# A change to a kernel

A Trainium2 kernel in Tile. Each change is traced through the code before it is run; then its result is given, and at the end why.

## The inputs

From the reference program:

~~~python
D_MODEL = 1024
BATCH = 1
SEQ = 512
DEPTH = 1
MLA_HEADS = 4
QK_NOPE_DIM = 64
QK_ROPE_DIM = 32
V_HEAD_DIM = 64
Q_RANK = D_MODEL // 4
KV_RANK = D_MODEL // 8
ROPE_BASE = 10000.0
Q_BLOCK = 128
SG_GROUPS = 4
SG_WIDTH = D_MODEL // 4
SG_CHUNK = 128
CONV_WIDTH = D_MODEL // 4
CONV_K = 3
POOL_WINDOWS = (2, 4, 8, 16)
POOL_WIDTH = D_MODEL // 4
POOL_GROUP = POOL_WIDTH // 4
N_BRANCH = 4
D_FF = 4 * D_MODEL
EPS = 1e-6
N_IN = Q_RANK + KV_RANK + QK_ROPE_DIM + 2 * SG_WIDTH + 3 * CONV_WIDTH + POOL_WIDTH + N_BRANCH * D_MODEL
kernel_name = 'hybrid_gated_mla_sgmlp_conv_pool_block'
_first_inputs = setup_inputs
_narrow_inputs = setup_inputs
~~~

The reference program's inputs, by name, type and shape:

~~~text
x: float32 [1, 512, 1024]
positions: int32 [1, 512]
norm_mix_pre: float32 [1, 1024]
w_in: float32 [1, 1024, 6048]
gate_b: float32 [1, 4096]
q_norm: float32 [1, 256]
w_uq: float32 [1, 256, 384]
kv_norm: float32 [1, 128]
w_ukv: float32 [1, 128, 512]
w_br_mla: float32 [1, 256, 1024]
sg_ln_g: float32 [1, 256]
sg_ln_b: float32 [1, 256]
sg_w: float32 [1, 4, 128, 128]
sg_b: float32 [1, 4, 128]
w_br_sg: float32 [1, 256, 1024]
conv_w: float32 [1, 3, 256]
w_br_conv: float32 [1, 256, 1024]
pool_w: float32 [1, 4, 64, 64]
pool_scale: float32 [1, 256]
w_br_pool: float32 [1, 256, 1024]
w_out: float32 [1, 1024, 1024]
norm_mix_post: float32 [1, 1024]
norm_ffn_pre: float32 [1, 1024]
w_ff1: float32 [1, 1024, 4096]
w_ff2: float32 [1, 4096, 1024]
norm_ffn_post: float32 [1, 1024]
~~~

## The kernel

This version passes the check below.

~~~python
import math
from contextlib import ExitStack
import numpy as np
import concourse.bass as bass
import concourse.tile as tile
from concourse import mybir
from concourse.masks import make_identity
F32 = mybir.dt.float32
F32R = mybir.dt.float32r
I32 = mybir.dt.int32
AF = mybir.ActivationFunctionType
ALU = mybir.AluOpType
AX = mybir.AxisListType
PSUM = bass.MemoryType.PSUM
P = 128
S = 512
NT = S // P
D = 1024
KD = D // P
H = 4
DN, DR, DV = 64, 32, 64
DQ = DN + DR
QR, KVR = 256, 128
NA = QR + KVR + DR
SGW = 256
DFF = 4096
NFF = DFF // P
EPS = 1e-6
WINDOWS = (2, 4, 8, 16)
WARM = 8
TWO_PI = 2.0 * math.pi
def _pieces(v, bits):
    out = []
    for b in bits:
        if b is None or v == 0.0:
            out.append(float(np.float32(v)))
            v = 0.0
            continue
        m, e = math.frexp(v)
        c = math.ldexp(round(math.ldexp(m, b)), e - b)
        out.append(c)
        v -= c
    return out
def _centred(v):
    return v - TWO_PI * round(v / TWO_PI)
_C0 = dict(gpre=KD, invf=16)
_C1 = dict(gateb=32, qn=2, kvn=1, convw=6, pscale=2, invw=2, invc=32, sgb=256, lng=256, lnb=256, sgw=512)
def _cols(spec):
    at, o = {}, 0
    for k, n in spec.items():
        at[k] = (o, o + n)
        o += n
    return at, o
C0, NC0 = _cols(_C0)
C1, NC1 = _cols(_C1)
def build(ctx, tc, d, out):
    nc = tc.nc
    DVE, POOL = nc.vector, nc.gpsimd
    class InOrder:
        def __init__(self, engine, on):
            self.engine, self.on = engine, on
        def __getattr__(self, name):
            op = getattr(self.engine, name)
            def issue(*a, **k):
                ins = op(*a, **k)
                if self.on:
                    tc.keep_in_program_order(ins)
                return ins
            return issue
    PE, ACT = InOrder(nc.tensor, True), InOrder(nc.scalar, False)
    def f(t):
        return t.bitcast(F32)
    const = ctx.enter_context(tc.tile_pool(name="const", bufs=1))
    wp = ctx.enter_context(tc.tile_pool(name="wp", bufs=1))
    def load(src, n=1024):
        raw = wp.tile([P, 1024], F32, tag="raw", name="raw", bufs=3)
        nc.sync.dma_start(raw[:, :n], src)
        return raw
    def split_w(raw, n=1024):
        hi = wp.tile([P, 1024], F32R, tag="wh", name="wh", bufs=5)
        lo = wp.tile([P, 1024], F32R, tag="wl", name="wl", bufs=5)
        ACT.copy(hi[:, :n], raw[:, :n])
        DVE.tensor_tensor(lo[:, :n], raw[:, :n], f(hi)[:, :n], ALU.subtract)
        return hi, lo
    def weights(src, n=1024):
        return split_w(load(src, n), n)
    def mm3(ps, lhs, rhs, start, stop):
        PE.matmul(ps, lhs[0], rhs[0], start=start, stop=False)
        PE.matmul(ps, lhs[0], rhs[1], start=False, stop=False)
        PE.matmul(ps, lhs[1], rhs[0], start=False, stop=stop)
    def sl(pair, *ix):
        return pair[0][ix], pair[1][ix]
    def rsqrt(dst, src, n):
        POOL.tensor_tensor(dst, src, nhalf[:, :n], ALU.pow)
    c0 = const.tile([P, NC0], F32, name="c0")
    c1 = const.tile([P, NC1], F32, name="c1")
    pos = const.tile([P, NT], I32, name="pos")
    POOL.dma_start(pos, d["pos"])
    ident = const.tile([P, P], F32, name="ident")
    make_identity(nc, ident)
    ones = const.tile([P, P], F32, name="ones")
    POOL.memset(ones, 1.0)
    nhalf = const.tile([P, 8], F32, name="nhalf")
    POOL.memset(nhalf, -0.5)
    warm = const.tile([P, P], F32, name="warm")
    DVE.memset(warm, 0.0)
    act0 = const.tile([P, 1], F32, name="act0")
    ACT.copy(act0, warm[:, :1])
    mask = const.tile([P, P], F32, name="mask")
    POOL.memset(mask, 0.0)
    POOL.affine_select(out=mask, in_=mask, compare_op=ALU.is_ge, fill=-3.0e38, base=0,
                       pattern=[[-1, P]], channel_multiplier=1)
    def k0(n):
        return c0[:, C0[n][0]:C0[n][1]]
    def k1(n):
        return c1[:, C1[n][0]:C1[n][1]]
    s1 = ctx.enter_context(ExitStack())
    zp = s1.enter_context(tc.tile_pool(name="zp", bufs=1))
    outs = s1.enter_context(tc.tile_pool(name="outs", bufs=1))
    gp = s1.enter_context(tc.tile_pool(name="gp", bufs=1))
    mm = ctx.enter_context(tc.tile_pool(name="mm", bufs=8, space=PSUM))
    def bank(name):
        return mm.tile([P, 512], F32, tag="mm", name=name)
    ps = bank("warm")
    for _ in range(WARM):
        PE.matmul(ps[:, :P], warm, warm, start=True, stop=True)
    zh = zp.tile([P, KD, S], F32R, name="zh")
    zl = zp.tile([P, KD, S], F32R, name="zl")
    z = (zh, zl)
    rbc = zp.tile([P, S], F32, name="rbc")
    rx = zp.tile([P, NT], F32, name="rx")
    cs = zp.tile([P, 2, NT, 16], F32, name="cs")
    def halves(name):
        return [outs.tile([P, 2, S], F32R, name=f"{name}{c}") for c in "hl"]
    aT, bT, cT, dT = halves("a"), halves("b"), halves("c"), halves("d")
    s2 = ExitStack()
    st = s2.enter_context(tc.tile_pool(name="st", bufs=1, reuse_waits="tile"))
    groups = ((0, 1), (1, 2), (2, 4), (4, 6), (6, 8))
    xts, was = [], []
    for a, b in groups:
        xt = st.tile([P, 2, S], F32, tag="xT", name="xT", bufs=4)
        if a == 0:
            nc.sync.dma_start(xt[:, 0, :S // 2], d["xT"][:, 0, :S // 2])
            nc.sync.dma_start(c0, d["c0"])
        else:
            nc.sync.dma_start(xt[:, :b - a, :], d["xT"][:, a:b, :])
        xts.append(xt)
        wa = st.tile([P, 2, NA], F32, tag="wA", name="wA", bufs=3)
        nc.sync.dma_start(wa[:, :b - a, :], d["wA"][:, a:b, :])
        was.append(wa)
        if a == 0:
            nc.sync.dma_start(xt[:, 0, S // 2:], d["xT"][:, 0, S // 2:])
    wv = [load(d["wV"][i]) for i in range(2)]
    wah = st.tile([P, KD, NA], F32R, name="wah")
    wal = st.tile([P, KD, NA], F32R, name="wal")
    cos, sin = cs[:, 0], cs[:, 1]
    def rope_tables():
        n2, n1 = 2.0 ** 22, 2.0 ** 11
        c_a, c_b, c_c = _pieces(TWO_PI, (12, 12, None))
        ph = _pieces(_centred(n2), (11, 11, None))
        th = _pieces(_centred(n1), (11, 11, None))
        def small(name, dt=F32):
            return st.tile([P, NT, 16], dt, name=name)
        posf = st.tile([P, NT], F32, name="posf")
        DVE.tensor_copy(posf, pos)
        ang, ii = small("ang"), small("ii", I32)
        kn, km, kk_, sres, lres = small("kn"), small("km"), small("kk"), small("sres"), small("lres")
        DVE.tensor_tensor(ang, posf.unsqueeze(2).broadcast_to([P, NT, 16]),
                          k0("invf").unsqueeze(1).broadcast_to([P, NT, 16]), ALU.mult)
        def rint(dst, src, scale):
            DVE.tensor_scalar(ii, src, scale, None, ALU.mult)
            DVE.tensor_copy(dst, ii)
        def fma(dst, a, c, b):
            DVE.scalar_tensor_tensor(dst, a, c, b, ALU.mult, ALU.add)
        rint(kn, ang, 1.0 / n2)
        fma(ang, kn, -n2, ang)
        rint(km, ang, 1.0 / n1)
        fma(lres, km, -n1, ang)
        DVE.tensor_scalar(sres, km, th[0], None, ALU.mult)
        fma(sres, kn, ph[0], sres)
        rint(kk_, sres, 1.0 / TWO_PI)
        fma(sres, kk_, -c_a, sres)
        fma(sres, kk_, -c_b, sres)
        fma(sres, km, th[1], sres)
        fma(sres, kn, ph[1], sres)
        fma(sres, kk_, -c_c, sres)
        fma(sres, km, th[2], sres)
        fma(sres, kn, ph[2], sres)
        rint(kk_, lres, 1.0 / TWO_PI)
        fma(lres, kk_, -c_a, lres)
        fma(lres, kk_, -c_b, lres)
        fma(lres, kk_, -c_c, lres)
        DVE.tensor_tensor(sres, sres, lres, ALU.add)
        rint(kk_, sres, 1.0 / TWO_PI)
        fma(sres, kk_, -c_a, sres)
        fma(sres, kk_, -c_b, sres)
        fma(sres, kk_, -c_c, sres)
        top = 3.1415925
        DVE.tensor_scalar(sres, sres, top, -top, ALU.min, ALU.max)
        DVE.scalar_tensor_tensor(lres, sres, -1.0, sres, ALU.mult, ALU.max)
        DVE.tensor_scalar(lres, lres, -1.0, 0.5 * math.pi, ALU.mult, ALU.add)
        return lres, sres
    psA = [bank("psA") for _ in range(NT)]
    for (a, b), xt, wa in zip(groups, xts, was):
        if a == 1:
            angles = rope_tables()
        for k in range(a, b):
            g = k0("gpre")[:, k:k + 1]
            if k == 0:
                DVE.tensor_copy(wah[:, k, :], wa[:, k - a, :])
            for c in (slice(0, S // 2), slice(S // 2, S)) if k == 0 else (slice(0, S),):
                ACT.activation(zh[:, k, c], xt[:, k - a, c], AF.Copy, scale=g)
                ins = DVE.scalar_tensor_tensor(zl[:, k, c], xt[:, k - a, c], g, f(zh)[:, k, c], ALU.mult, ALU.subtract)
                if k == 0:
                    tc.keep_in_program_order(ins)
            if k:
                ACT.copy(wah[:, k, :], wa[:, k - a, :])
            DVE.tensor_tensor(wal[:, k, :], wa[:, k - a, :], f(wah)[:, k, :], ALU.subtract)
            for i, (zz, ww) in enumerate(((zh, wah), (zl, wah), (zh, wal))):
                for t in range(NT):
                    PE.matmul(psA[t][:, :NA], zz[:, k, t * P:(t + 1) * P], ww[:, k, :],
                              start=k == 0 and i == 0, stop=k == KD - 1 and i == 2)
    wv = [split_w(w) for w in wv]
    ssx = st.tile([P, NT], F32, name="ssx")
    for t in range(NT):
        xk = st.tile([P, D], F32, tag="xk", name="xk", bufs=3)
        nc.sync.dma_start(xk, d["x"][t * P:(t + 1) * P, :])
        ACT.activation(xk, xk, AF.Square, accum_out=ssx[:, t:t + 1])
    ACT.on = True
    ACT.activation(cos, angles[0], AF.Sin)
    ACT.activation(sin, angles[1], AF.Sin)
    DVE.tensor_scalar(ssx, ssx, 1.0 / D, EPS, ALU.mult, ALU.add)
    rsqrt(rx, ssx, NT)
    dg = gp.tile([P, S], F32, tag="g", name="dg", bufs=6)
    for t in range(NT):
        DVE.tensor_scalar(dg[:, t * P:(t + 1) * P], ident, rx[:, t:t + 1], None, ALU.mult)
    nc.sync.dma_start(c1, d["c1"])
    s2.close()
    s3 = ExitStack()
    sp = s3.enter_context(tc.tile_pool(name="sp", bufs=1, reuse_waits="tile"))
    bp = s3.enter_context(tc.tile_pool(name="bp", bufs=1, reuse_waits="tile"))
    def split(dst, j, src):
        ACT.copy(dst[0][:, j, :], src)
        DVE.tensor_tensor(dst[1][:, j, :], src, f(dst[0])[:, j, :], ALU.subtract)
    ahead = {}
    def feature_block(name, i):
        w = ahead.pop((name, i), None) or weights(d[name][i])
        ps = bank("fb")
        for k in range(KD):
            mm3(ps, sl(w, slice(None), slice(k * P, (k + 1) * P)), sl(z, slice(None), k, slice(None)), k == 0, k == KD - 1)
        return ps
    def branches():
        gv = bp.tile([P, NT, SGW], F32, name="gv")
        mv = bp.tile([P, NT, 2], F32, name="mv")
        rv = bp.tile([P, NT], F32, name="rv")
        wsg = bp.tile([P, 4, P], F32, name="wsg")
        wpo = bp.tile([P, 2, P], F32, name="wpo")
        for t in range(NT):
            ps = bank("sgv")
            for k in range(KD):
                mm3(ps[:, :SGW], sl(z, slice(None), k, slice(t * P, (t + 1) * P)),
                    sl(wv[k // 4], slice(None), slice((k % 4) * SGW, (k % 4 + 1) * SGW)), k == 0, k == KD - 1)
            ACT.activation(gv[:, t, :], ps[:, :SGW], AF.Gelu_apprx_tanh, scale=rx[:, t:t + 1])
            bs = bp.tile([P, 6], F32, tag="bs", name="bs", bufs=2)
            DVE.bn_stats(bs, gv[:, t, :])
            DVE.bn_aggr(mv[:, t, :], bs)
            yield
        POOL.affine_select(out=wsg, in_=k1("sgw").rearrange("p (g t) -> p g t", g=4), compare_op=ALU.is_ge,
                           fill=0.0, base=0, pattern=[[0, 4], [1, P]], channel_multiplier=-1)
        POOL.memset(wpo, 0.0)
        for g in range(4):
            o = (g % 2) * 64
            nc.sync.dma_start(wpo[o:o + 64, g // 2, o:o + 64], d["wpool"][g])
        def scaled(dst, i):
            DVE.tensor_tensor(dst, feature_block("wF", i), rbc, ALU.mult)
        def tmp(name, n=S):
            return bp.tile([P, 528], F32, tag=name, name=name)[:, :n]
        us_ = []
        for j in range(2):
            u = bp.tile([P, S], F32, tag="po", name="gu", bufs=2)
            scaled(u, j)
            ACT.activation(u, u, AF.Gelu_apprx_tanh)
            us_.append(u)
            yield
            if j:
                continue
            DVE.tensor_scalar(rv, mv[:, :, 1], EPS, None, ALU.add)
            rsqrt(rv, rv, NT)
            for t in range(NT):
                DVE.tensor_scalar(gv[:, t, :], gv[:, t, :], mv[:, t, 0:1], rv[:, t:t + 1], ALU.subtract, ALU.mult)
                DVE.tensor_tensor(gv[:, t, :], gv[:, t, :], k1("lng"), ALU.mult)
                DVE.tensor_tensor(gv[:, t, :], gv[:, t, :], k1("lnb"), ALU.add)
        for j in range(2):
            ps = bank("sg")
            for n in range(NT):
                for gg in range(2):
                    g = 2 * j + gg
                    PE.matmul(ps[gg * 64:(gg + 1) * 64, n * P:(n + 1) * P], gv[:, n, g * 64:(g + 1) * 64], wsg[:, g, :],
                              start=True, stop=True)
            s = tmp("s")
            DVE.tensor_tensor(s.rearrange("p (n t) -> p n t", n=NT), ps.rearrange("p (n t) -> p n t", n=NT),
                              k1("sgb")[:, j * P:(j + 1) * P].unsqueeze(1).broadcast_to([P, NT, P]), ALU.add)
            DVE.tensor_tensor(s, us_[j], s, ALU.mult)
            split(bT, j, s)
        def mix(j, po):
            ps = bank("pm")
            PE.matmul(ps, wpo[:, j, :], po, start=True, stop=True)
            sc = k1("pscale")[:, j:j + 1]
            ACT.activation(dT[0][:, j, :], ps, AF.Copy, scale=sc)
            DVE.scalar_tensor_tensor(dT[1][:, j, :], ps, sc, f(dT[0])[:, j, :], ALU.mult, ALU.subtract)
        pooled = []
        for j in range(2):
            pp = tmp("zc", S + 16)
            POOL.memset(pp[:, :16], 0.0)
            scaled(pp[:, 16:], 8 + j)
            src, sums, w = pp, [], 1
            while w < WINDOWS[2 * j + 1]:
                dst = tmp(("u", "s")[len(sums) % 2], S + 16)
                a = 2 * w - 1
                DVE.tensor_tensor(dst[:, a:], src[:, a:], src[:, a - w:S + 16 - w], ALU.add)
                sums.append(dst)
                src, w = dst, 2 * w
            po = bp.tile([P, S], F32, tag="po", name="po", bufs=2)
            for gg in range(2):
                r = slice(gg * 64, (gg + 1) * 64)
                sw = sums[-2 + gg]
                DVE.scalar_tensor_tensor(po[r], sw[r, 16:], k1("invw")[r, j:j + 1], pp[r, 16:], ALU.mult, ALU.subtract)
                DVE.tensor_tensor(po[r, :16], sw[r, 16:32], k1("invc")[r, j * 16:(j + 1) * 16], ALU.mult)
                DVE.tensor_tensor(po[r, :16], po[r, :16], pp[r, 16:32], ALU.subtract)
            pooled.append(po)
            yield
        cw = k1("convw")
        for j in range(2):
            zc = tmp("zc", S + 2)
            xin, y = tmp("u"), tmp("s")
            POOL.memset(zc[:, :2], 0.0)
            scaled(xin, 2 + 3 * j)
            mix(j, pooled[j])
            yield
            scaled(zc[:, 2:], 3 + 3 * j)
            DVE.tensor_tensor(zc[:, 2:], zc[:, 2:], xin, ALU.mult)
            DVE.tensor_scalar(y, zc[:, 0:S], cw[:, j * 3:j * 3 + 1], None, ALU.mult)
            for k in (1, 2):
                DVE.scalar_tensor_tensor(y, zc[:, k:k + S], cw[:, j * 3 + k:j * 3 + k + 1], y, ALU.mult, ALU.add)
            yield
            bg = tmp("u")
            scaled(bg, 4 + 3 * j)
            DVE.tensor_tensor(y, y, bg, ALU.mult)
            split(cT, j, y)
            yield
    def gate(b, i):
        ps = feature_block("wG", 4 * b + i)
        g = gp.tile([P, S], F32, tag="g", name="g", bufs=6)
        DVE.tensor_tensor(g, ps, rbc, ALU.mult)
        return g
    gates = []
    def merge(b):
        for i, g in enumerate(gates):
            ACT.activation(g, g, AF.Sigmoid, bias=k1("gateb")[:, i * 8 + b:i * 8 + b + 1])
        w = weights(d["wB"][b])
        prev = None
        for i, br in ((1, bT), (2, cT), (3, dT), (0, aT)):
            g = gates[i]
            ps = bank("y")
            for k in range(2):
                mm3(ps, sl(w, slice(None), slice((2 * i + k) * P, (2 * i + k + 1) * P)),
                    sl(br, slice(None), k, slice(None)), k == 0, k == 1)
            DVE.tensor_tensor(g, g, ps, ALU.mult)
            if prev is not None:
                DVE.tensor_tensor(g, g, prev, ALU.add)
            prev = g
        ACT.copy(mh[:, b, :], prev)
        DVE.tensor_tensor(ml[:, b, :], prev, f(mh)[:, b, :], ALU.subtract)
        gates.clear()
    others = branches()
    done = object()
    def other():
        if next(others, done) is done and len(gates) < 4:
            gates.append(gate(0, len(gates)))
    s3a = ExitStack()
    ap_ = s3a.enter_context(tc.tile_pool(name="ap", bufs=1, reuse_waits="tile"))
    cA = ap_.tile([P, NT, NA], F32, name="cA")
    ssc = ap_.tile([P, 2, NT], F32, name="ssc")
    rc = ap_.tile([P, 2, NT], F32, name="rc")
    sq = ap_.tile([P, QR], F32, name="sq")
    for t in range(NT):
        ACT.activation(sq, psA[t][:, :QR], AF.Square, accum_out=ssc[:, 0, t:t + 1])
        ACT.activation(sq[:, :KVR], psA[t][:, QR:QR + KVR], AF.Square, accum_out=ssc[:, 1, t:t + 1])
    ahead["wF", 0] = weights(d["wF"][0])
    wq = weights(d["uq"], 2 * H * DQ)
    wk = weights(d["ukv"], H * (DN + DV))
    DVE.tensor_tensor(rc[:, 0], rx, rx, ALU.mult)
    for j, n in enumerate((QR, KVR)):
        DVE.tensor_tensor(ssc[:, j], ssc[:, j], rc[:, 0], ALU.mult)
        DVE.tensor_scalar(ssc[:, j], ssc[:, j], 1.0 / n, EPS, ALU.mult, ALU.add)
    rsqrt(rc.rearrange("p a t -> p (a t)"), ssc.rearrange("p a t -> p (a t)"), 2 * NT)
    for j in range(2):
        DVE.tensor_tensor(rc[:, j], rc[:, j], rx, ALU.mult)
    for t in range(NT):
        ACT.activation(cA[:, t, :QR], psA[t][:, :QR], AF.Copy, scale=rc[:, 0, t:t + 1])
        DVE.tensor_scalar(cA[:, t, QR:QR + KVR], psA[t][:, QR:QR + KVR], rc[:, 1, t:t + 1], None, ALU.mult)
        DVE.tensor_scalar(cA[:, t, QR + KVR:], psA[t][:, QR + KVR:NA], rx[:, t:t + 1], None, ALU.mult)
    def rope(x1, x2, cos, sin, tmp):
        a, b, c, e = tmp
        DVE.tensor_tensor(a, x1, cos, ALU.mult)
        DVE.tensor_tensor(b, x2, sin, ALU.mult)
        DVE.tensor_tensor(c, x2, cos, ALU.mult)
        DVE.tensor_tensor(e, x1, sin, ALU.mult)
        DVE.tensor_tensor(x1, a, b, ALU.subtract)
        DVE.tensor_tensor(x2, c, e, ALU.add)
    def rtmp():
        return [ap_.tile([P, 4, 16], F32, tag=f"rt{j}", name=f"rt{j}", bufs=2) for j in range(4)]
    rope(cA[:, :, NA - 32:NA - 16], cA[:, :, NA - 16:], cos, sin, rtmp())
    other()
    other()
    psr = bank("psr")
    for t in range(NT):
        PE.matmul(psr[:, t * P:(t + 1) * P], ones, dg[:, t * P:(t + 1) * P], start=True, stop=True)
    DVE.tensor_copy(rbc, psr)
    other()
    other()
    def transposed(dst, src, scale):
        ps = bank("tr")
        for t in range(NT):
            PE.transpose(ps[:, t * P:(t + 1) * P], src(t), ident)
        ACT.activation(dst[0], ps, AF.Copy, scale=scale)
        DVE.scalar_tensor_tensor(dst[1], ps, scale, f(dst[0]), ALU.mult, ALU.subtract)
    cq, ck = cT, sl(dT, slice(None), 0, slice(None))
    for j in range(2):
        transposed(sl(cq, slice(None), j, slice(None)), lambda t: cA[:, t, j * P:(j + 1) * P], k1("qn")[:, j:j + 1])
    transposed(ck, lambda t: cA[:, t, QR:QR + P], k1("kvn"))
    qT = [[sp.tile([DQ, S], F32R, name=f"q{c}{h}") for c in "hl"] for h in range(H)]
    kT = [[sp.tile([DQ, S], F32R, name=f"k{c}{h}") for c in "hl"] for h in range(H)]
    def split_rows(dst, rows, src):
        ACT.copy(dst[0][rows, :], src)
        DVE.tensor_tensor(dst[1][rows, :], src, f(dst[0])[rows, :], ALU.subtract)
    v = sp.tile([P, NT, H * DV], F32, name="v")
    ACT.on = False
    other()
    ps = bank("kr")
    for t in range(NT):
        PE.transpose(ps[:DQ, t * P:(t + 1) * P], cA[:, t, NA - DQ:], ident)
    for h in range(H):
        split_rows(kT[h], slice(DN, DQ), ps[DN:DQ, :])
    q = ap_.tile([P, NT, H * DQ], F32, name="q")
    qr = q[:, :, H * DN:].rearrange("p t (h e) -> p t h e", h=H)
    for t in range(NT):
        ps = bank("q")
        for k in range(2):
            mm3(ps[:, :H * DQ], sl(cq, slice(None), k, slice(t * P, (t + 1) * P)),
                sl(wq, slice(None), slice(k * H * DQ, (k + 1) * H * DQ)), k == 0, k == 1)
        ACT.copy(q[:, t], ps[:, :H * DQ])
        rope(qr[:, t, :, :16], qr[:, t, :, 16:],
             cos[:, t].unsqueeze(1).broadcast_to([P, H, 16]), sin[:, t].unsqueeze(1).broadcast_to([P, H, 16]), rtmp())
    for j in range(2):
        ps = bank("kn")
        mm3(ps, sl(wk, slice(None), slice(j * P, (j + 1) * P)), ck, True, True)
        split_rows(kT[2 * j], slice(0, DN), ps[:DN, :])
        split_rows(kT[2 * j + 1], slice(0, DN), ps[DN:, :])
    for t in range(NT):
        ps = bank("v")
        mm3(ps[:, :H * DV], sl(ck, slice(None), slice(t * P, (t + 1) * P)), sl(wk, slice(None), slice(H * DN, 512)), True, True)
        ACT.copy(v[:, t, :], ps[:, :H * DV])
    other()
    for j in range(3):
        ps = bank("qT")
        for t in range(NT):
            PE.transpose(ps[:, t * P:(t + 1) * P], q[:, t, j * P:(j + 1) * P], ident)
        if j < 2:
            split_rows(qT[2 * j], slice(0, DN), ps[:DN, :])
            split_rows(qT[2 * j + 1], slice(0, DN), ps[DN:, :])
        else:
            for h in range(H):
                split_rows(qT[h], slice(DN, DQ), ps[h * DR:(h + 1) * DR, :])
    other()
    s3a.close()
    scale = DQ ** -0.5
    s3c = ExitStack()
    tp = s3c.enter_context(tc.tile_pool(name="tp", bufs=1, reuse_waits="tile"))
    po, sums, held = {}, {}, {}
    def scores(t, h):
        n = (t + 1) * P
        if h == 0:
            sums[t] = tp.tile([P, H], F32, tag="sums", name="sums", bufs=2)
        ps = bank("s")
        wide = max(n, 2 * P)
        mm3(ps[:, :wide], sl(qT[h], slice(None), slice(t * P, n)), sl(kT[h], slice(None), slice(0, wide)), True, True)
        DVE.tensor_tensor(ps[:, t * P:n], ps[:, t * P:n], mask, ALU.add)
        m = tp.tile([P, 2], F32, tag="m", name="m", bufs=3)
        DVE.reduce_max(m[:, 0:1], ps[:, :n], axis=AX.X)
        DVE.tensor_scalar(m[:, 1:2], m[:, 0:1], -scale, None, ALU.mult)
        p = tp.tile([P, S], F32, tag="p", name="p", bufs=3)
        ACT.activation(p[:, :n], ps[:, :n], AF.Exp, bias=m[:, 1:2], scale=scale, accum_out=sums[t][:, h:h + 1])
        held[t, h] = p
    def turn(t, h):
        p, n = held.pop((t, h)), (t + 1) * P
        ps = bank("pT")
        for j in range(t + 1):
            PE.transpose(ps[:, j * P:(j + 1) * P], p[:, j * P:(j + 1) * P], ident)
        pT = tp.tile([P, S], F32, tag="pT", name="pT", bufs=3)
        ACT.copy(pT[:, :n], ps[:, :n])
        held[t, h] = pT
    def values(t, h):
        pT = held.pop((t, h))
        if h == 0:
            po[t] = bank("po")
        for j in range(t + 1):
            PE.matmul(po[t][:, h * DV:(h + 1) * DV], pT[:, j * P:(j + 1) * P], v[:, j, h * DV:(h + 1) * DV],
                      start=j == 0, stop=j == t)
        if h == H - 1:
            r = tp.tile([P, H], F32, tag="rs", name="rs", bufs=2)
            DVE.reciprocal(r, sums[t])
            o = tp.tile([P, H, DV], F32, tag="o", name="o", bufs=2)
            DVE.tensor_tensor(o, po[t][:, :H * DV].rearrange("p (h e) -> p h e", h=H),
                              r.unsqueeze(2).broadcast_to([P, H, DV]), ALU.mult)
            held[t] = o
    def heads(t):
        o = held.pop(t).rearrange("p h e -> p (h e)")
        ps = bank("oT")
        for j in range(2):
            PE.transpose(ps[:, j * P:(j + 1) * P], o[:, j * P:(j + 1) * P], ident)
        src = ps[:, :2 * P].rearrange("p (j q) -> p j q", j=2)
        dst = sl(aT, slice(None), slice(None), slice(t * P, (t + 1) * P))
        ACT.copy(dst[0], src)
        DVE.tensor_tensor(dst[1], src, f(aT[0])[:, :, t * P:(t + 1) * P], ALU.subtract)
    steps = [(t, h) for t in reversed(range(NT)) for h in range(H)]
    for i in range(len(steps) + 6):
        if i < len(steps):
            scores(*steps[i])
        if i % 2 == 0:
            other()
        if 0 <= i - 2 < len(steps):
            turn(*steps[i - 2])
        if 0 <= i - 4 < len(steps):
            values(*steps[i - 4])
        if 0 <= i - 6 < len(steps) and steps[i - 6][1] == H - 1:
            heads(steps[i - 6][0])
    for _ in others:
        pass
    s3c.close()
    s3.close()
    right = dict(side="right")
    xp = ctx.enter_context(tc.tile_pool(name="xp", bufs=1, reuse_waits="tile", **right))
    x1 = xp.tile([P, NT, D], F32, name="x1")
    gmix = xp.tile([P, D], F32, name="gmix")
    gffn = xp.tile([P, D], F32, name="gffn")
    r2 = xp.tile([P, NT], F32, name="r2")
    mp = ctx.enter_context(ExitStack())
    mpool = mp.enter_context(tc.tile_pool(name="mp", bufs=1, reuse_waits="tile", **right))
    mh = mpool.tile([P, KD, S], F32R, name="mh")
    ml = mpool.tile([P, KD, S], F32R, name="ml")
    mT = (mh, ml)
    for b in range(KD):
        while len(gates) < 4:
            gates.append(gate(b, len(gates)))
        merge(b)
    nc.sync.dma_start(gmix, d["gmix"].partition_broadcast(P))
    nc.sync.dma_start(gffn, d["gffn"].partition_broadcast(P))
    for t in range(NT):
        nc.sync.dma_start(x1[:, t, :], d["x"][t * P:(t + 1) * P, :])
    s1.close()
    hs = ExitStack()
    hp_ = hs.enter_context(tc.tile_pool(name="hp", bufs=1, reuse_waits="tile"))
    hh_ = hp_.tile([P, KD, S], F32R, name="hh")
    hl_ = hp_.tile([P, KD, S], F32R, name="hl")
    h2 = (hh_, hl_)
    ws = ExitStack()
    wk_ = ws.enter_context(tc.tile_pool(name="wk", bufs=1, reuse_waits="tile"))
    yg = wk_.tile([P, NT, D], F32, name="yg")
    stt = wk_.tile([P, NT, 4], F32, name="stt")
    def norm_scale(dst, tmp, a, b):
        DVE.tensor_scalar(tmp, b, a, 1.0 / D, ALU.add, ALU.mult)
        rsqrt(dst, tmp, 1)
    def ff1(j, w, ps, lo, hi):
        for k in range(KD):
            mm3(ps[:, lo:hi], sl(w, slice(None), slice(k * P, (k + 1) * P)), sl(h2, slice(None), k, slice(lo, hi)),
                k == 0, k == KD - 1)
    def turn_h(t):
        for j in range(2):
            pt = bank("tr2").rearrange("p (k q) -> p k q", k=4)
            for k in range(4):
                PE.transpose(pt[:, k, :], yg[:, t, (4 * j + k) * P:(4 * j + k + 1) * P], ident)
            dst = sl(h2, slice(None), slice(4 * j, 4 * j + 4), slice(t * P, (t + 1) * P))
            ACT.copy(dst[0], pt)
            DVE.tensor_tensor(dst[1], pt, f(hh_)[:, 4 * j:4 * j + 4, t * P:(t + 1) * P], ALU.subtract)
        sq = wk_.tile([P, D], F32, tag="sq", name="sq", bufs=2)
        ACT.activation(sq, x1[:, t, :], AF.Square, accum_out=stt[:, t, 3:4])
        DVE.tensor_scalar(stt[:, t, 3:4], stt[:, t, 3:4], 1.0 / D, EPS, ALU.mult, ALU.add)
        DVE.reciprocal(r2[:, t:t + 1], stt[:, t, 3:4])
    for hf in range(2):
        wo = [weights(d["wO"][hf, c]) for c in range(4)]
        for t in range(NT):
            ps = bank("wo")
            for k in range(KD):
                mm3(ps, sl(mT, slice(None), k, slice(t * P, (t + 1) * P)),
                    sl(wo[k // 2], slice(None), slice((k % 2) * 512, (k % 2 + 1) * 512)), k == 0, k == KD - 1)
            cols = slice(hf * 512, (hf + 1) * 512)
            sq = wk_.tile([P, D], F32, tag="sq", name="sq", bufs=2)
            ACT.activation(sq[:, :512], ps, AF.Square, accum_out=stt[:, t, hf:hf + 1])
            DVE.tensor_tensor(yg[:, t, cols], ps, gmix[:, cols], ALU.mult)
            if hf == 0:
                DVE.tensor_scalar(stt[:, t, 0:1], stt[:, t, 0:1], D * EPS, None, ALU.add)
                continue
            if t:
                turn_h(t - 1)
            norm_scale(stt[:, t, 2:3], stt[:, t, 3:4], stt[:, t, 0:1], stt[:, t, 1:2])
            for c in (slice(0, 512), slice(512, D)):
                DVE.scalar_tensor_tensor(x1[:, t, c], yg[:, t, c], stt[:, t, 2:3], x1[:, t, c], ALU.mult, ALU.add)
                DVE.tensor_tensor(yg[:, t, c], x1[:, t, c], gffn[:, c], ALU.mult)
    EARLY = 4
    early = []
    for j in range(EARLY):
        if j == EARLY - 1:
            turn_h(NT - 1)
        w, ps = weights(d["w1"][j]), bank("z")
        ff1(j, w, ps, 0, 256)
        early.append((j, w, ps))
    ws.close()
    mp.close()
    up = ctx.enter_context(tc.tile_pool(name="up", bufs=1, reuse_waits="tile", **right))
    u = [up.tile([P, 8, S], F32, name=f"u{j}") for j in range(4)]
    fo = up.tile([P, NT, 512], F32, name="fo")
    gpost = up.tile([P, D], F32, name="gpost")
    nc.sync.dma_start(gpost, d["gpost"].partition_broadcast(P))
    sst = up.tile([P, NT, 4], F32, name="sst")
    us = ctx.enter_context(tc.tile_pool(name="us", bufs=3, reuse_waits="tile", **right))
    acc = [bank("acc") for _ in range(NT)]
    pend = []
    def usplit(j):
        uj = u[j // 8][:, j % 8, :]
        uh = us.tile([P, S], F32R, tag="uh", name="uh")
        ul = us.tile([P, S], F32R, tag="ul", name="ul")
        DVE.tensor_copy(uh, uj)
        DVE.tensor_tensor(ul, uj, f(uh), ALU.subtract)
        return uh, ul
    def ff2(dst, j, w, us_, t, first=0, last=NFF - 1):
        mm3(dst[t], sl(us_, slice(None), slice(t * P, (t + 1) * P)), sl(w, slice(None), slice((j % 2) * 512, (j % 2 + 1) * 512)),
            j == first, j == last)
    w2 = {}
    def second(j, us_):
        if j % 2 == 0:
            w2[0] = weights(d["w2"][0, j // 2])
        for t in range(NT):
            ff2(acc, j, w2[0], us_, t)
    def finish(j, ps):
        r = us.tile([P, S], F32, tag="r", name="r", bufs=2)
        ACT.activation(r, ps, AF.Relu)
        ACT.activation(u[j // 8][:, j % 8, :], r, AF.Square)
        pend.append((j, usplit(j)))
    for j, w, ps in early:
        ff1(j, w, ps, 256, 512)
        finish(j, ps)
    for j in range(EARLY, NFF):
        w, ps = weights(d["w1"][j]), bank("z")
        ff1(j, w, ps, 0, 512)
        while len(pend) > 1:
            second(*pend.pop(0))
        finish(j, ps)
    while pend:
        second(*pend.pop(0))
    for t in range(NT):
        sq = us.tile([P, S], F32, tag="r", name="r", bufs=2)
        ACT.activation(sq, acc[t], AF.Square, scale=r2[:, t:t + 1], accum_out=sst[:, t, 0:1])
        DVE.tensor_scalar(sst[:, t, 0:1], sst[:, t, 0:1], D * EPS, None, ALU.add)
        DVE.scalar_tensor_tensor(fo[:, t, :], acc[t], r2[:, t:t + 1], gpost[:, :512], ALU.mult, ALU.mult)
    hs.close()
    lp = ctx.enter_context(tc.tile_pool(name="lp", bufs=1, reuse_waits="tile"))
    acc2 = [bank("acc2") for _ in range(NT)]
    LAST = 6
    held = []
    for j in range(NFF):
        if j % 2 == 0:
            w = weights(d["w2"][1, j // 2])
        us_ = usplit(j) if j < NFF - LAST else None
        if us_ is None:
            uh = lp.tile([P, S], F32R, name=f"luh{j}")
            ul = lp.tile([P, S], F32R, name=f"lul{j}")
            uj = u[j // 8][:, j % 8, :]
            DVE.tensor_copy(uh, uj)
            DVE.tensor_tensor(ul, uj, f(uh), ALU.subtract)
            held.append((j, w, (uh, ul)))
        else:
            for t in range(NT):
                ff2(acc2, j, w, us_, t)
    for t in range(NT):
        for j, w, us_ in held:
            ff2(acc2, j, w, us_, t)
        sq = us.tile([P, S], F32, tag="r", name="r", bufs=2)
        f2 = lp.tile([P, D], F32, tag="f2", name="f2", bufs=2)
        ACT.activation(sq, acc2[t], AF.Square, scale=r2[:, t:t + 1], accum_out=sst[:, t, 1:2])
        norm_scale(sst[:, t, 2:3], sst[:, t, 3:4], sst[:, t, 0:1], sst[:, t, 1:2])
        DVE.scalar_tensor_tensor(f2[:, 512:], acc2[t], r2[:, t:t + 1], gpost[:, 512:], ALU.mult, ALU.mult)
        DVE.scalar_tensor_tensor(f2[:, :512], fo[:, t, :], sst[:, t, 2:3], x1[:, t, :512], ALU.mult, ALU.add)
        nc.sync.dma_start(out[t * P:(t + 1) * P, :512], f2[:, :512])
        DVE.scalar_tensor_tensor(f2[:, 512:], f2[:, 512:], sst[:, t, 2:3], x1[:, t, 512:], ALU.mult, ALU.add)
        nc.sync.dma_start(out[t * P:(t + 1) * P, 512:], f2[:, 512:])
def layout(i):
    a = {k: np.asarray(v)[0] for k, v in i.items()}
    x = a["x"]
    wi = a["w_in"]
    o = np.cumsum([0, QR, KVR, DR, SGW, SGW, 256, 256, 256, 256])
    c = lambda v: np.ascontiguousarray(v)
    def kp(w):
        return w.reshape(-1, P, w.shape[1]).transpose(1, 0, 2)
    def blocks(w):
        k, n = w.shape
        return w.reshape(k // P, P, n // P, P).transpose(2, 1, 0, 3).reshape(n // P, P, -1)
    def pairs(w):
        k = w.shape[0]
        return c(w.reshape(k // 256, 2, P, 2, 512).transpose(3, 0, 2, 1, 4).reshape(2, k // 256, P, 1024))
    col = lambda v: v.reshape(-1, P).T
    every = lambda v: np.broadcast_to(v.reshape(1, -1), (P, v.size))
    g = {}
    g["xT"] = c(kp(x.T))
    g["x"] = c(x)
    g["pos"] = c(a["positions"].reshape(NT, P).T)
    g["wA"] = c(kp(wi[:, :NA]))
    g["wV"] = c(kp(wi[:, o[4]:o[5]]).reshape(P, 2, 1024).transpose(1, 0, 2))
    wx, wb, wc = (blocks(wi[:, o[n]:o[n + 1]]) for n in (5, 6, 7))
    g["wF"] = c(np.stack([*blocks(wi[:, o[3]:o[4]]), wx[0], wc[0], wb[0], wx[1], wc[1], wb[1], *blocks(wi[:, o[8]:o[9]])]))
    gb = blocks(wi[:, o[9]:]).reshape(4, 8, P, 1024).transpose(1, 0, 2, 3)
    g["wG"] = c(gb.reshape(32, P, 1024))
    br = np.concatenate([a["w_br_mla"], a["w_br_sg"], a["w_br_conv"], a["w_br_pool"]], 0)
    g["wB"] = c(blocks(br))
    uq = a["w_uq"].reshape(QR, H, DQ)
    g["uq"] = c(kp(np.concatenate([uq[:, :, :DN].reshape(QR, -1), uq[:, :, DN:].reshape(QR, -1)], 1)).reshape(P, -1))
    ukv = a["w_ukv"].reshape(KVR, H, DN + DV)
    g["ukv"] = c(np.concatenate([ukv[:, :, :DN].reshape(KVR, -1), ukv[:, :, DN:].reshape(KVR, -1)], 1))
    g["wpool"] = c(a["pool_w"])
    g["wO"] = pairs(a["w_out"])
    g["w1"] = c(blocks(a["w_ff1"]))
    g["w2"] = pairs(a["w_ff2"])
    for n, k in (("gmix", "norm_mix_post"), ("gffn", "norm_ffn_pre"), ("gpost", "norm_ffn_post")):
        g[n] = c(a[k])
    invf = (np.float32(10000.0) ** (-np.arange(0, DR, 2, dtype=np.float32) / np.float32(DR))).astype(np.float32)
    win = np.repeat(np.array(WINDOWS, np.float32), 64)
    cnt = np.minimum(np.arange(1, 17, dtype=np.float32)[None, :], win[:, None])
    g["c0"] = c(np.concatenate([col(a["norm_mix_pre"]), every(invf)], 1).astype(np.float32))
    parts = dict(
        gateb=col(a["gate_b"]), qn=col(a["q_norm"]), kvn=col(a["kv_norm"]),
        convw=a["conv_w"].reshape(3, 2, P).transpose(2, 1, 0).reshape(P, 6),
        pscale=col(a["pool_scale"]), invw=col(np.float32(1) / win),
        invc=(np.float32(1) / cnt).reshape(2, P, 16).transpose(1, 0, 2).reshape(P, 32),
        sgb=np.repeat(a["sg_b"].reshape(2, 2, 1, P), 64, axis=2).reshape(2, P, P).transpose(1, 0, 2).reshape(P, 256),
        lng=every(a["sg_ln_g"]), lnb=every(a["sg_ln_b"]),
        sgw=a["sg_w"].transpose(2, 0, 1).reshape(P, 512),
    )
    g["c1"] = c(np.concatenate([parts[k] for k in _C1], 1))
    return g
def kernel(**inputs):
    import concourse.bacc as bacc
    from concourse.bass_utils import run_bass_kernel_spmd
    arrays = layout(inputs)
    nc = bacc.Bacc("TRN2", target_bir_lowering=False, num_devices=1)
    d = {k: nc.dram_tensor(f"in_{k}", v.shape, mybir.dt.from_np(v.dtype), kind="ExternalInput").ap()
         for k, v in arrays.items()}
    out = nc.dram_tensor("out", (S, D), F32, kind="ExternalOutput").ap()
    with tile.TileContext(nc) as tc, ExitStack() as ctx:
        build(ctx, tc, d, out)
    r = run_bass_kernel_spmd(nc, [{f"in_{k}": v for k, v in arrays.items()}], core_ids=[0])
    return np.asarray(r.results[0]["out"]).reshape(1, S, D)
~~~

## The check

Each version is built for the chip and then run in the instruction-level simulator with its race detector on. The run must end, and the outputs must be finite and agree with the reference within bounds. A version can fail by a data race, a semaphore race, a deadlock, NaN or inf, wrong values, a read of memory that it has not written, or a refusal by the build. The simulator fills memory that was never written with NaN and refuses most reads of bytes that still belong to an earlier tile. Tile gives a tile its slot at its first write; tiles of one tag take their slots in the order in which the code first writes them, while other ready work may be reordered; a deadlock over slots is found when the kernel is built. The race detector takes semaphore waits and drains, with what follows from them, as order. Queue order serves between TensorE's matmuls and transposes, except in the row-tile case below; on another engine it does not order a compute instruction's write after an earlier compute instruction's read, whatever the distance. It also counts as data races, when nothing orders them, two engines on one PSUM bank and 32-partition quadrant, reads included; two matmuls from different row tiles of one tiling mode into one bank and quadrant; and two Pool instructions in which different Q7 cores both read or both write the same 16 partitions, the cores being counted from each operand's start partition. A wait on an engine's compute instruction covers its earlier compute instructions. Most reads of SBUF or PSUM bytes last written under another tensor's name are refused, padding included.

## Change 1, to the kernel above

~~~diff
--- before.py
+++ after.py
@@ -290,18 +290,19 @@
                 DVE.tensor_scalar(gv[:, t, :], gv[:, t, :], mv[:, t, 0:1], rv[:, t:t + 1], ALU.subtract, ALU.mult)
                 DVE.tensor_tensor(gv[:, t, :], gv[:, t, :], k1("lng"), ALU.mult)
                 DVE.tensor_tensor(gv[:, t, :], gv[:, t, :], k1("lnb"), ALU.add)
-        for j in range(2):
-            ps = bank("sg")
-            for n in range(NT):
-                for gg in range(2):
-                    g = 2 * j + gg
-                    PE.matmul(ps[gg * 64:(gg + 1) * 64, n * P:(n + 1) * P], gv[:, n, g * 64:(g + 1) * 64], wsg[:, g, :],
-                              start=True, stop=True)
-            s = tmp("s")
-            DVE.tensor_tensor(s.rearrange("p (n t) -> p n t", n=NT), ps.rearrange("p (n t) -> p n t", n=NT),
-                              k1("sgb")[:, j * P:(j + 1) * P].unsqueeze(1).broadcast_to([P, NT, P]), ALU.add)
-            DVE.tensor_tensor(s, us_[j], s, ALU.mult)
-            split(bT, j, s)
+        def spatial():
+            for j in range(2):
+                ps = bank("sg")
+                for n in range(NT):
+                    for gg in range(2):
+                        g = 2 * j + gg
+                        PE.matmul(ps[gg * 64:(gg + 1) * 64, n * P:(n + 1) * P], gv[:, n, g * 64:(g + 1) * 64], wsg[:, g, :],
+                                  start=True, stop=True)
+                s = tmp("s")
+                DVE.tensor_tensor(s.rearrange("p (n t) -> p n t", n=NT), ps.rearrange("p (n t) -> p n t", n=NT),
+                                  k1("sgb")[:, j * P:(j + 1) * P].unsqueeze(1).broadcast_to([P, NT, P]), ALU.add)
+                DVE.tensor_tensor(s, us_[j], s, ALU.mult)
+                split(bT, j, s)
         def mix(j, po):
             ps = bank("pm")
             PE.matmul(ps, wpo[:, j, :], po, start=True, stop=True)
@@ -313,6 +314,8 @@
             pp = tmp("zc", S + 16)
             POOL.memset(pp[:, :16], 0.0)
             scaled(pp[:, 16:], 8 + j)
+            if j == 0:
+                spatial()
             src, sums, w = pp, [], 1
             while w < WINDOWS[2 * j + 1]:
                 dst = tmp(("u", "s")[len(sums) % 2], S + 16)
~~~

### Trace

1. The diff, hunk by hunk.
- Hunk 1 wraps the spatial-gating loop in `def spatial()`, body unchanged. It touches PSUM tag `mm` (`bank("sg")`, bufs=8), `gv`, `wsg`, `us_` (tag `po` in `bp`, bufs=2), `tmp("s")` (tag `s`, bufs=1), `k1("sgb")` and `bT`.
- Hunk 2 calls `spatial()` inside the pooling loop at `j == 0`, after `scaled(pp[:, 16:], 8 + j)` and before the window sums. Ahead of it now stand `tmp("zc", S + 16)`, the Pool memset, the load and split of `wF[8]` (tags `raw`, `wh`, `wl`) and one `bank("fb")`.

2. Where the moved code sits among the yields. `branches()` yields four times in the `t` loop (calls 1 to 4 of `other()`). Call 5 runs gu `j=0`. Call 6, after the `qT` and `kn` work, runs the layer norm on `gv` and gu `j=1`. Call 7, after the `qT` transposes, used to run spatial and then pooling `j=0` up to its `yield`. No `yield` lies between the old and the new position, so the reordering stays within call 7. Nothing outside the generator is traced in between.

3. Does the nested function capture a wrong name? `spatial` has its own locals `j`, `ps`, `n`, `gg`, `g`, `s`. The pooling loop's `j` stays 0 after the call, so `WINDOWS[2 * j + 1]` is 4 as before. It reads `gv`, `wsg`, `us_`, `tmp`, `split` and `bT` by closure, all bound before call 7. The call runs once, because of `if j == 0`.

4. Who writes each read byte first? `gv` is normalised in call 6. `wsg` is written by `affine_select` in call 5. `us_[0]` and `us_[1]` are written by `scaled(u, j)` and the Gelu in calls 5 and 6. `c1` was loaded before `s2.close()`. `bT` is written here and first read in `merge`, after `for _ in others`. All writers precede their readers in trace order.

5. Tag `s`, one slot of [128, 528] fp32. New first-write order in call 7:
- spatial `j=0`: s_a, last read by `split(bT, 0, s)`;
- spatial `j=1`: s_b, last read by `split(bT, 1, s)`;
- pooling `w=1`: `a=1`, `dst` is tag `u`, reads `pp[:, 1:]` and `pp[:, 0:527]`;
- pooling `w=2`: `a=3`, `dst` is tag `s` (s_c), reads `u[:, 3:]` and `u[:, 1:526]`.

Could s_c need the slot while s_b still has a later reader? Both readers of s_b lie inside `spatial()`, which returns before the `while`. The tag order s_a, s_b, s_c is the one the old code had.

6. Tag `po`, two slots. This is why the position of the call matters. `us_[0]` and `us_[1]` hold both slots until `DVE.tensor_tensor(s, us_[j], s, ALU.mult)`. The pooled tile is first written by `DVE.scalar_tensor_tensor(po[r], sw[r, 16:], ...)`, which follows the sums and therefore the call. At `j=0`, `po` takes the slot of `us_[0]`. At `j=1` (call 8), it takes the slot of `us_[1]`. The multiplies that free the slots depend on s_a, s_b and the `sg` banks, and none of these depends on `po`. The call stands above the `po` allocation, so no cycle forms here.

7. Tag `zc`, one slot. `pp` is its first tile, written by `POOL.memset(pp[:, :16], 0.0)` and `scaled(pp[:, 16:], 8)`. Its readers are the `w=1` sum and the `po` lines. It now stays live across `spatial()`, which never allocates `zc`. The next `zc` tile is `pp` of `j=1`, one call later. Columns 0 to 527 of `pp` are all written before the first sum.

8. Weight tags `wh` and `wl`, five slots each. Split order: `wv[0]`, `wv[1]`, `wF0`, `wq`, `wk`, `wF1`, `wF8`. Last readers: `wv` in call 4, `wF0` in call 5, `wq` in the `q` loop, `wk` in the `v` loop, `wF1` in call 6. All of these precede call 7 in trace order. `wF8` needs a slot freed by matmuls that stand earlier in TensorE program order, and `spatial()` loads no weights. The order within `raw`, `wh` and `wl` is unchanged.

9. PSUM tag `mm` under TensorE program order. Old order in call 7: sg0, sg1, fb. New order: fb, sg0, sg1. What is live? `psA` was released by the `cA` writes. `kr`, `q`, `kn`, `v` and the three `qT` banks have readers traced before call 7. `po[t]` and the score banks come later. The `fb` bank is read by `DVE.tensor_tensor(dst, feature_block("wF", i), rbc, ALU.mult)`, which needs only the 24 matmuls, `rbc`, and the `zc` slot. Is there a cycle through `keep_in_program_order`? The `sg` matmuls now follow the `fb` matmuls. Those need the `wF8` split: `ACT.copy(hi...)` and a VectorE subtract, both depending only on the DMA and a free slot. `ACT.on = False` was set before call 5, so ScalarE is not pinned here. Every slot wait points to an earlier traced reader, and at most three of eight banks are held by call 7.

10. Accumulation bits in the `sg` bank. For `j=0, n=0, gg=0` the output is partitions 0 to 63, columns 0 to 127. For `n=3, gg=1` it is partitions 64 to 127, columns 384 to 511. Each has `start=True, stop=True`. The Trainium skill, "PSUM — Partial Sum Buffer", states that such a matmul clears bits rather than data over its own bank and quadrants, and overwrites. Earlier columns keep their values. The `fb` group (`k == 0` starts, `k == 7` stops) is finished in TensorE order before sg0 and occupies another live tile or a released slot.

11. Races among new neighbours. On TensorE, the last `fb` matmul has K=128 and M=128, and the first `sg` matmul has K=128 and M=64. Both operands start at partition 0, so no different row tiles meet. On VectorE, the write to `pp[:, 16:]` now precedes the `sg` add, and they share no bytes. On Pool, the memset of `pp[:, :16]` moves only relative to TensorE, VectorE and ScalarE work. The last Pool instruction traced before it is still `rsqrt(rv, rv, NT)`. Each `sg` bank is read by VectorE alone, after its eight matmuls. The kernel has no hand-written semaphores, and no tile critical section is added. The dependencies are the same tile accesses that Tile tracks.

12. Space and values. No tile, tag, shape or `bufs` changes, so the pool totals stay the same. Every instruction has the same operands as before, and spatial and `scaled(pp..., 8)` share no written data. `bT` and the pooled results are unchanged.

13. Weighing. No fault was found in data flow, banks or legality. The riskiest item is a slot cycle on tag `po` or `s`, since `us_` fills both `po` slots. It is closed by `if j == 0: spatial()` standing above the `while` and above `po = bp.tile([P, S], F32, tag="po", ...)`, so the `us_[j]` multiplies precede the first write of `po`. The version is expected to build, run to the end and match the reference.

Verdict before the run: it passes the check (chance of passing: 93 in 100).

### Result

The version passed the check.

## Why change 1 passed

A near version deadlocked:

~~~text
DeadlockException: Deadlock detected!
Tile zc_912 (needed by I-913, InstMemset from kernel.py::315) is waiting for a slot of tag 'zc' (without tag= or offset=, a tile's tag is its name) of pool 'bp' (bufs=1); all of that tag's slots are held by zc_824.
Tile po_862 (needed by I-863, InstTensorScalarPtr from kernel.py::328) is waiting for a slot of tag 'po' (without tag= or offset=, a tile's tag is its name) of pool 'bp' (bufs=2); all of that tag's slots are held by gu_595, gu_759.
[cut]
~~~

From that version to this one:

~~~diff
--- before.py
+++ after.py
@@ -315,4 +315,6 @@
             POOL.memset(pp[:, :16], 0.0)
             scaled(pp[:, 16:], 8 + j)
+            if j == 0:
+                spatial()
             src, sums, w = pp, [], 1
             while w < WINDOWS[2 * j + 1]:
@@ -331,6 +333,4 @@
             pooled.append(po)
             yield
-            if j == 0:
-                spatial()
         cw = k1("convw")
         for j in range(2):
~~~

The weak place is tag `po` in pool `bp`, `bufs=2`. Both slots are held by the `gu` tiles in `us_` until `DVE.tensor_tensor(s, us_[j], s, ALU.mult)` in `spatial()`. The deciding rule is Tile's slot rule as the check states it, and the printed message bears out its first half: `po_862` waits for its slot at the instruction that first writes it. A tile gets its slot at its first write, and tiles of one tag are first written in code order.

Here `if j == 0: spatial()` stands above the `while` and above `po = bp.tile([P, S], F32, tag="po", ...)`. Both `gu` tiles and both of `spatial()`'s `s` tiles finish without needing anything from the pooling sums.

The near version calls `spatial()` after the `yield`. The message shows `po_862` waiting on `gu_595, gu_759`, whose last readers are those multiplies. The rest is cut, but the code shows the cycle closing through tag `s`, which has one slot. The `w=2` sum takes that slot first, and the `gg=1` lines writing `po` read it, so `spatial()`'s `tmp("s")` never gets it. `zc_912` is downstream: `zc_824` is `pp` of `j=0`, the only earlier tile of that tag, still due to be read by the blocked `po` lines.

That deadlock was found at build time, so no program resulted. This version was not run on a chip.

The trace in hindsight. Step 6 decided it, with step 5: in code order both `us_[j]` multiplies precede the first write of `po`, and `spatial()`'s `s` tiles precede the `w=2` sum.

Step 2 is false in "Call 6, after the `qT` and `kn` work". Call 6 follows the `kr`, `q`, `kn` and `v` loops; the three `qT` transpose banks come between calls 6 and 7. Step 4 is false in `bT` "first read in `merge`". `split` reads `f(dst[0])[:, j, :]` right after `ACT.copy` writes it. Step 5 miscounts in "Both readers of s_b": the multiply by `us_[j]` reads it as well as the two instructions of `split`, and all three lie inside `spatial()`. Step 9 is false in "both depending only on the DMA and a free slot": the VectorE subtract also reads `f(hi)`, so it waits for the `ACT.copy`. None of these errors affects the outcome.

Step 6's pairing of each `po` with a particular `us_` slot was assumed, not shown. The pass settles the slot-cycle doubts of steps 5 to 9 for the build and the simulator.

To carry over. When a block that last reads tiles of a shared Tile tag is moved later, list which tiles fill that tag's `bufs` slots. Check that the block still precedes the first write of the next tile of that tag, and of any one-slot scratch tag it also allocates.
